# A change to a kernel

A Trainium2 kernel in Tile. Each change is traced through the code before it is run; then its result is given, and at the end why.

## The inputs

From the reference program:

~~~python
D_MODEL = 1024
BATCH = 1
SEQ = 1024
DEPTH = 1
DEC_BATCH = 8
DEC_SEQ = 8
PAST_LEN = 4096
PAGE_SIZE = 128
SSM_CH = 16
SSM_WIDTH = D_MODEL
SSM_GROUPS = SSM_WIDTH // SSM_CH
SSM_STATE = 64
HEAD_DIM = 64
HEADS_PER_GROUP = D_MODEL // 128
WINDOWS = (128, 512, 2048)
DILATIONS = (1, 4, 16)
N_ATTN_GROUPS = len(WINDOWS)
ATTN_WIDTH = N_ATTN_GROUPS * HEADS_PER_GROUP * HEAD_DIM
ATTN_OUT = HEADS_PER_GROUP * HEAD_DIM
PROJ_WIDTH = SSM_WIDTH + 3 * ATTN_WIDTH + 2 * D_MODEL
PEER_HEADS = 8
PEER_TOPK = 16
N_KEYS = 128
N_EXPERTS = N_KEYS * N_KEYS
PEER_HALF = 128
TOKEN_BLOCK = 128
EPS = 1e-6
kernel_name = "hybrid_s5_dilated_peer_decode_step"
~~~

The reference program's inputs, by name, type and shape:

~~~text
x_prompt: float32 [1, 1024, 1024]
x_sample: float32 [8, 8, 1024]
state_ssm_re: float32 [1, 8, 64, 64]
state_ssm_im: float32 [1, 8, 64, 64]
cache_kv_w128: float32 [1, 8, 128, 2, 8, 64]
cache_kv_w512: float32 [1, 8, 512, 2, 8, 64]
cache_kv_w2048: float32 [1, 8, 2048, 2, 8, 64]
g_mix: float32 [1, 1024]
w_in: float32 [1, 1024, 7680]
lam_re: float32 [1, 64, 64]
lam_im: float32 [1, 64, 64]
log_dt: float32 [1, 64]
b_re: float32 [1, 64, 64, 16]
b_im: float32 [1, 64, 64, 16]
c_re: float32 [1, 64, 16, 64]
c_im: float32 [1, 64, 16, 64]
d_skip: float32 [1, 64, 16]
w_glu_a: float32 [1, 1024, 1024]
w_glu_b: float32 [1, 1024, 1024]
w_attn_proj: float32 [1, 512, 1024]
w_out: float32 [1, 1024, 1024]
g_ffn: float32 [1, 1024]
w_qp: float32 [1, 1024, 2048]
sub_keys: float32 [1, 8, 2, 128, 128]
u_tab: float32 [1, 16384, 1024]
v_tab: float32 [1, 16384, 1024]
g_final: float32 [1024]
~~~

## The kernel

This version passes the check below. Parts that the changes do not touch are left out, as marked.

~~~python
from contextlib import ExitStack
import concourse.bass as bass
import concourse.tile as tile
from concourse import mybir
F32 = mybir.dt.float32
F32R = mybir.dt.float32r
I32 = mybir.dt.int32
U32 = mybir.dt.uint32
AF = mybir.ActivationFunctionType
ALU = mybir.AluOpType
AX = mybir.AxisListType
PSUM = bass.MemoryType.PSUM
DRAM = bass.MemoryType.DRAM
D = 1024
NEG = -1.0e30
LO = -3.0e38
DIL = (1, 4, 16)
EPS = 1e-6
NP, NT = (576, 512), (512, 576)
SPLITS = {512: ((0, 512),), 576: ((0, 288), (288, 576))}
TILES = {512: (0, 128, 256, 384), 576: (0, 128, 256, 384, 448)}
RATE = 1.9
WB = 3
# ... lines 24 to 35 stand in the diff
LOOK_AT = tuple(sum(LOOK_N[:i]) for i in range(4))
class Prog:
    def __init__(self, tc, a, stop=None):
        self.tc, self.nc, self.a, self.stop = tc, tc.nc, a, stop
        self.marks = []
        self.sides, self.inside, self.last = {}, False, None
    def mark(self, name):
        n = [i.name for i in self.nc.cur_bb.bb.instructions[-1:]]
        self.marks.append((name, int(n[0].split("-")[1]) + 1 if n else 0))
    def mm(self, out, lhsT, rhs, **kw):
        self.last = self.nc.tensor.matmul(out, lhsT=lhsT, rhs=rhs, **kw)
    def beside(self, name, gen, rate):
        self.sides[name] = [gen, rate, 0.0]
    def pace(self, name, rate):
        if name in self.sides:
            self.sides[name][1] = rate
    def tick(self, us):
        if self.inside:
            return
        for name in list(self.sides):
            s = self.sides[name]
            s[2] += us * s[1]
            while s[2] > 0 and name in self.sides:
                c = self.step(name)
                if name == "ahead":
                    us += c
    def step(self, name):
        s = self.sides[name]
        self.inside = True
        at = self.marks[-1][0]
        self.mark(name)
        c = next(s[0], None)
        self.mark(at)
        self.inside = False
        if c is None:
            del self.sides[name]
        else:
            s[2] -= c
        return c or 0.0
    def drain(self, name):
        while name in self.sides:
            c = self.step(name)
            if name == "ahead" and "gather" in self.sides:
                s = self.sides["gather"]
                s[2] += c * s[1]
                while s[2] > 0:
                    self.step("gather")
    def run_all(self, gen):
        for c in gen:
            self.tick(c)
    def after(self, inst):
        self.tc.add_manual_dep(inst.ins, self.last.ins.name, mybir.DependencyInfo(mybir.DependencyClass.NoSync, mybir.DependencyReason.DATA),
                               reason="pace")
        return inst
    def load_piece(self, src, n=1024, view=None):
        nc, wp = self.nc, self.wp
        raw = wp.tile([128, n], F32, name="wraw", tag="wraw", bufs=3)
# ... lines 93 to 99 left out
        return self.ps.tile([128, 512], F32, name="mm", tag="mm", bufs=5)
    def trt(self):
        return self.ps.tile([128, 512], F32, name="tr", tag="tr", bufs=2)
    def gemm_t(self, srcs, x, tiles, evac):
        nc = self.nc
        xh, xl = x
        p2 = [self.load_piece(s) for s in srcs]
        for ti, c0 in enumerate(tiles):
            ps = self.mmt()
            n = 0
            for dp in range(2):
                h, l = p2[dp]
                for d in range(4):
                    k = dp * 4 + d
                    w = slice(d * 256, d * 256 + 256)
                    for st, mv in ((xh, h), (xh, l), (xl, h)):
                        self.mm(ps[:, :256], st[:, k, c0:c0 + 128], mv[:, w], start=n == 0, stop=n == 23)
                        n += 1
            evac(ti, ps)
            yield 2.6
    def gemm_f(self, src, x, splits, nd=8, get=None):
        nc = self.nc
        xh, xl = x
        h, l = self.load_piece(src, nd * 128)
        out = []
        for c0, c1 in splits:
            ps = get() if get else self.mmt()
            n = 0
            for d in range(nd):
                w = slice(d * 128, d * 128 + 128)
                for st, mv in ((h, xh), (h, xl), (l, xh)):
                    self.mm(ps[:, :c1 - c0], st[:, w], mv[:, d, c0:c1], start=n == 0, stop=n == nd * 3 - 1)
                    n += 1
            out.append(ps)
        self.tick(0.64 * nd)
        return out
    def split(self, dh, dl, src, scale=1.0):
        nc = self.nc
        if scale == 1.0:
            nc.scalar.copy(dh, src)
            nc.vector.tensor_sub(dl, src, dh.bitcast(F32))
# ... lines 141 to 150 stand in the diff
        nc.vector.scalar_tensor_tensor(xn, xt, ss[:, 2:3], g[:rows], op0=ALU.mult, op1=ALU.mult)
        return xn
    def rsqrt(self, ss):
        v = self.nc.vector
        x, y, t = ss[:, 1:2], ss[:, 2:3], ss[:, 3:4]
        v.tensor_scalar(x, ss[:, 0:1], 1.0 / D, EPS, op0=ALU.mult, op1=ALU.add)
        v.tensor_scalar(t.bitcast(I32), x.bitcast(I32), 1, None, op0=ALU.logical_shift_right)
        v.tensor_copy(y, t.bitcast(I32))
# ... lines 159 to 165 stand in the diff
    def to_t(self, xn, rows, x, c0):
        nc = self.nc
        for b in range(2):
            ps = self.trt()
            v = ps.rearrange("p (d t) -> p d t", d=4)
            for d in range(4):
                k = (b * 4 + d) * 128
                nc.tensor.transpose(v[:, d, :rows], xn[:rows, k:k + 128], self.ident[:rows, :rows])
            self.split(x[0][:, b * 4:b * 4 + 4, c0:c0 + rows], x[1][:, b * 4:b * 4 + 4, c0:c0 + rows], v[:, :, :rows])
    def constants(self, cp):
        nc = self.nc
        self.ident = cp.tile([128, 128], F32, name="ident")
        nc.vector.memset(self.ident, 1.0)
        nc.gpsimd.affine_select(self.ident, self.ident, pattern=[[-1, 128]], compare_op=ALU.is_equal, fill=0.0,
                                base=0, channel_multiplier=1)
        self.mask = []
        for ty in range(2):
            m = cp.tile([128, 256], F32, name=f"mask{ty}")
            nc.vector.memset(m, 0.0)
            pv, cu = m[:, :128], m[:, 128:]
            nc.gpsimd.affine_select(cu, cu, pattern=[[-1, 128]], compare_op=ALU.is_ge, fill=NEG, base=0,
                                    channel_multiplier=1)
            if ty == 0:
                nc.gpsimd.affine_select(pv, pv, pattern=[[1, 128]], compare_op=ALU.is_ge, fill=NEG, base=0,
                                        channel_multiplier=-1)
            else:
                for x in (pv, cu):
                    nc.gpsimd.affine_select(x, x, pattern=[[-32, 4], [0, 32]], compare_op=ALU.is_ge, fill=NEG,
                                            base=0, channel_multiplier=1)
                    nc.gpsimd.affine_select(x, x, pattern=[[32, 4], [0, 32]], compare_op=ALU.is_ge, fill=NEG,
                                            base=31, channel_multiplier=-1)
            self.mask.append(m)
        self.io113 = cp.tile([128, sum(LOOK_N)], F32, name="io113")
        for o, m in zip(LOOK_AT, LOOK_MAX):
            at = 0
            for p in range(m):
                nb = m // (p + 1)
                nc.gpsimd.iota(self.io113[:, o:o + nb], pattern=[[1, nb]], base=at, channel_multiplier=0,
                               allow_small_or_imprecise_dtypes=True)
                at += 16 // (p + 1)
# ... lines 206 to 215 stand in the diff
            cp = es.enter_context(tc.tile_pool(name="consts", bufs=1))
            dp = self.dp = es.enter_context(tc.tile_pool(name="dram", bufs=1, space=DRAM))
            self.ps = es.enter_context(tc.tile_pool(name="ps", bufs=1, space=PSUM))
            self.wp = es.enter_context(tc.tile_pool(name="wp", bufs=1))
            self.cp = cp
            self.constants(cp)
            d = lambda n, s: dp.tile(s, F32, name=n)
            self.scr = []
            for h in range(2):
                self.scr.append(dict(
                    u=d(f"u_scr{h}", [NP[h], D]), q=d(f"q_scr{h}", [3, 128, 4, 512]), k=d(f"k_scr{h}", [3, 512, 512]),
# ... lines 227 to 240 left out
    def phases(self, es):
        tc, nc = self.tc, self.nc
        with tc.tile_pool(name="xp0", bufs=1) as xp, tc.tile_pool(name="pj0", bufs=1) as pj:
            x = self.xtiles(0, xp)
            self.run_all(self.inputs(0, x, pj))
            self.mark("proju0")
            self.run_all(self.project_u(0, x, pj))
            self.mark("setup")
            self.ssm_setup()
            self.sample_masks()
            self.mark("ssm0")
            self.ssm(0)
            self.mark("proj0")
# ... lines 254 to 260 stand in the diff
        self.peer_keys(0)
        self.pace("ahead", FILL[4])
# ... lines 263 to 270 stand in the diff
        self.mark("keys1")
# ... lines 272 to 279 stand in the diff
        yield from self.project(1, x, pj)
    def exp(self, pool, x, n):
        nc = self.nc
        v = nc.vector
        t = lambda nm, dt=F32: pool.tile([128, n], dt, name=nm, tag="exp" + nm, bufs=2)
        k, r, p = t("k"), t("r"), t("p")
        magic = 12582912.0
        v.tensor_scalar(k, x, 1.4426950408889634, magic, op0=ALU.mult, op1=ALU.add)
# ... lines 288 to 302 left out
    def ssm_setup(self):
        tc, nc, a = self.tc, self.nc, self.a
        v = nc.vector
        with tc.tile_pool(name="ssmset", bufs=1) as sp:
# ... lines 307 to 393 left out
            for hf in range(2):
                gs = slice(hf * 32, hf * 32 + 32)
                V = sp.tile([128, 32, 8, 16], F32, name="V", tag="V", bufs=1)
# ... lines 397 to 412 left out
                for j in range(8):
# ... lines 414 to 417 left out
                    st = sp.tile([128, 4, 128], F32, name="pst", tag="pst", bufs=2)
# ... lines 419 to 421 left out
                for j in range(8):
                    g0 = hf * 32 + 4 * j
                    ps = self.trt()
                    pv = ps.rearrange("p (g x) -> p g x", g=4)[:16]
# ... lines 426 to 428 left out
                    st = sp.tile([16, 4, 128], F32, name="kst", tag="kst", bufs=2)
# ... lines 430 to 434 left out
    def xtiles(self, h, xp):
        return xp.tile([128, 8, NP[h]], F32R, name="xnH"), xp.tile([128, 8, NP[h]], F32R, name="xnL")
    def inputs(self, h, x, xl):
# ... lines 438 to 440 left out
        g = xl.tile([128, D], F32, name="gmix")
        nc.sync.dma_start(g, a["g_mix"].to_broadcast([128, D]))
        for i in range(len(TILES[NP[h]])):
            rows = 128 if i < 4 else 64
            xt = xl.tile([128, D], F32, name="xt", tag="xt", bufs=nb)[:rows]
            nc.sync.dma_start(xt, a["xp"][h * 512 + i * 128:h * 512 + (i + 1) * 128] if i < 4 else a["xs"])
            xn = self.rms(xl, xt, g, bufs=nb)
            self.to_t(xn, rows, x, i * 128)
            yield 1.0
# ... lines 450 to 478 stand in the diff
            o = pj.tile([128, 256], F32, name="po", tag="po", bufs=4)
            rows = slice(0, 128) if ti < 4 else slice(64, 128)
            nc.scalar.copy(o[rows], ps[rows, :256])
            d = dst[ti * 128:(ti + 1) * 128, cols] if ti < 4 else dst_s[:, cols]
            nc.sync.dma_start(d, o[rows])
        return evac
    def project_u(self, h, x, pj):
# ... lines 486 to 490 left out
    def project(self, h, x, pj):
# ... lines 492 to 522 left out
        for g, n in enumerate((128, 512, 1024)):
# ... lines 524 to 528 left out
            if h == 0:
                nc.sync.dma_start(a[f"kvs{g}"][:, 0, :], self.ks[g])
                nc.sync.dma_start(a[f"kvs{g}"][:, 1, :], self.vs[g])
    def ssm(self, h):
        tc, nc, a, s = self.tc, self.nc, self.a, self.scr[h]
        sm = h == 0
        nk = 64 + 8 * sm
        ng = 8 if h else 16
        v = nc.vector
        with tc.tile_pool(name=f"ssm{h}", bufs=1) as sp:
# ... lines 539 to 545 stand in the diff
            else:
                v.tensor_copy(X[:, o], self.hfin)
            urow = s["u"].rearrange("(k t) c -> k t c", t=8)
            for q in range(64 // ng):
                uk = big("uk")[:nk].rearrange("k (s c) -> k s c", s=8)
                nc.sync.dma_start(uk, urow[:, :, q * 16 * ng:(q + 1) * 16 * ng])
                ug = big("ug")[:nk].rearrange("k (g s c) -> k g s c", g=ng, s=8)
                nc.scalar.copy(ug, uk[:, ::-1, :].rearrange("k s (g c) -> k g s c", g=ng))
                P = big("P").rearrange("p (g n) -> p g n", g=ng)
                nc.sync.dma_start(P, self.Pd[:, q * ng:q * ng + ng])
                for j0 in range(0, ng, 4):
# ... lines 557 to 562 left out
                    ps = self.trt()
                    pv = ps[:, :4 * nk].rearrange("p (g k) -> p g k", g=4)
                    for j in range(4):
                        self.mm(pv[:, j, :], P[:, j0 + j, :], U[:, g0 + j, :], start=True, stop=True)
                    nc.scalar.copy(X[:, o + 1:o + 65, g0:g0 + 4].rearrange("p k g -> p g k"), pv[:, :, nk - 64:])
                    if sm:
                        nc.scalar.copy(X[:, 73:81, g0:g0 + 4].rearrange("p k g -> p g k"), pv[:, :, 0:8])
                self.tick(SSMT[0])
            a8 = sp.tile([128, 8, 2, 64], F32, name="a8")
# ... lines 572 to 589 stand in the diff
            for i in range(1, 8):
                step(xv[:, i], xv[:, i - 1], one, [128, 8, 64])
                self.tick(SSMT[1])
# ... lines 593 to 601 stand in the diff
            else:
                v.tensor_copy(self.hfin, X[:, 72])
                step(X[:, 73:81], X[:, 0:8], one, [128, 8, 64])
                nc.sync.dma_start(a["ssm_s"], X[:, 73:81])
            hrow = [self.scr[i]["hs"].rearrange("(k t) c -> k t c", t=8) for i in range(2)]
            for q in range(64 // ng):
                M = big("M").rearrange("p (g x) -> p g x", g=ng)
                nc.sync.dma_start(M, self.Mx[:, q * ng:q * ng + ng, :])
                Q = big("Q").rearrange("p (g x) -> p g x", g=ng)
                nc.sync.dma_start(Q, self.Qd[:, q * ng:q * ng + ng, :])
                Y = big("Y")[:nk].rearrange("k (t c) -> k t c", t=8)
                for j0 in range(0, ng, 4):
                    ps = self.trt()
                    pv = ps[:nk].rearrange("k (g x) -> k g x", g=4)
                    for j in range(4):
                        gl = j0 + j
# ... lines 618 to 622 left out
                cols = slice(q * 16 * ng, (q + 1) * 16 * ng)
                if sm:
                    nc.sync.dma_start(hrow[1][0:8, :, cols], Y[0:8])
                    nc.sync.dma_start(hrow[0][:, :, cols], Y[8:72])
                else:
                    nc.sync.dma_start(hrow[1][8:72, :, cols], Y)
                self.tick(SSMT[2])
    def nat(self, x, g, i):
        if g == 0:
            return x[..., i * 128:(i + 1) * 128]
        if g == 1:
            return x[..., i:512:4]
        return None
# ... lines 636 to 706 stand in the diff
        hps = slice(2 * hf, 2 * hf + 2)
        cols = slice(256 * hf, 256 * hf + 256)
        kT = ap.tile([128, 2, (4 + 4 * h) * 128], F32, name="kT", tag="kT", bufs=2)
        V = ap.tile([128, 4 + 4 * h, 256], F32, name="V", tag="V", bufs=2)
        q = ap.tile([128, 2, 512], F32, name="q", tag="q", bufs=2)
        ctx.update(kT=kT, V=V, q=q)
        nc.sync.dma_start(q, s["q"][g, :, hps])
        def load(dst, src, j0, step):
            sl = dst[:, j0:j0 + 3 * step + 1:step, :]
# ... lines 716 to 719 left out
            else:
                sv = src.rearrange("(l i r) f -> r l i f", i=4, r=4)
# ... lines 722 to 724 left out
        if h:
            sa = self.scr[0]
# ... lines 727 to 734 left out
        for i in range(4):
# ... lines 736 to 744 left out
            ps = self.trt()
            for hp in range(2):
                nc.tensor.transpose(ps[:, hp * 128:(hp + 1) * 128], kn[:, hp * 128:(hp + 1) * 128], self.ident)
            nc.scalar.copy(kT[:, :, own[i] * 128:(own[i] + 1) * 128], ps[:, :256].rearrange("p (a k) -> p a k", a=2))
            if h == 0:
                nc.sync.dma_start(self.kT[g, :, hps, i * 128:(i + 1) * 128], kT[:, :, own[i] * 128:(own[i] + 1) * 128])
    def attn_scores(self, h, ap, ctx, i, stat):
        nc = self.nc
        v = nc.vector
        g, hf, kT, q = ctx["g"], ctx["hf"], ctx["kT"], ctx["q"]
# ... lines 755 to 761 stand in the diff
            for h2 in range(2):
                rows = slice(h2 * 64, h2 * 64 + 64)
                pv = pss[h2][:, hp * 256:hp * 256 + nk]
                self.mm(pv, q[rows, hp, i * 128:(i + 1) * 128], kT[rows, hp, k0:k0 + nk], start=True, stop=True)
        for h2 in range(2):
            for hp in range(2):
                pv = pss[h2][:, hp * 256:hp * 256 + nk]
                hd = 2 * hp + h2
                v.tensor_tensor_reduce(sm[:, hd, 256 - nk:], pv, mask[:, 256 - nk:], 1.0, LO,
                                       ALU.add, ALU.max, stat[:, i, 0, 4 * hf + hd:4 * hf + hd + 1])
        v.tensor_scalar(stat[:, i, 2, 4 * hf:4 * hf + 4], stat[:, i, 0, 4 * hf:4 * hf + 4], -0.125, None, op0=ALU.mult)
        for hd in range(4):
            c = slice(4 * hf + hd, 4 * hf + hd + 1)
            nc.scalar.activation(sm[:, hd, 256 - nk:], sm[:, hd, 256 - nk:], AF.Exp, scale=0.125,
                                 bias=stat[:, i, 2, c], accum_out=stat[:, i, 1, c])
        self.tick(ATICK)
    def attend(self, h, ap, ctx, i, oT):
        nc = self.nc
        v = nc.vector
        g, hf, V, sm = ctx["g"], ctx["hf"], ctx["V"], ctx[i]
        hps = slice(2 * hf, 2 * hf + 2)
        k0 = ctx["k0"][i]
        nk = (ctx["own"][i] + 1) * 128 - k0
        po = self.mmt()
        js = range(2 if nk == 256 else 1)
        for hp in range(2):
            ps = self.trt()
            for h2 in range(2):
                for j in js:
                    c = 256 - nk + j * 128
                    nc.tensor.transpose(ps[:, (h2 * 2 + j) * 128:(h2 * 2 + j + 1) * 128],
                                        sm[:, 2 * hp + h2, c:c + 128], self.ident)
            pt = ap.tile([128, 512], F32, name="pt", tag="pt", bufs=3)
            copy = nc.scalar.copy if hp else v.tensor_copy
            if nk == 256:
                copy(pt, ps)
            else:
                w = lambda x: x.rearrange("p (a b k) -> p a b k", a=2, b=2)[:, :, 0, :]
                copy(w(pt), w(ps))
            for j in js:
                for h2 in range(2):
                    rows = slice(h2 * 64, h2 * 64 + 64)
                    self.mm(po[rows, hp * 128:(hp + 1) * 128],
                            V[:, k0 // 128 + j, (2 * hp + h2) * 64:(2 * hp + h2 + 1) * 64],
                            pt[:, (h2 * 2 + j) * 128:(h2 * 2 + j + 1) * 128], start=j == 0, stop=j == len(js) - 1)
        pov = po[:, :256].rearrange("p (a t) -> p a t", a=2)
        if g < 2:
            nc.scalar.copy(self.nat(oT[g][:, hps], g, i), pov)
        else:
            for hp in range(2):
                nc.scalar.copy(oT[g][:, 2 * hf + hp].rearrange("p (l r) -> p r l", r=16)[:, 4 * i:4 * i + 4, :],
                               pov[:, hp].rearrange("p (r l) -> p r l", r=4))
        self.tick(ATICK)
    def sample_masks(self):
        tc, nc = self.tc, self.nc
        v = nc.vector
        with tc.tile_pool(name="sm", bufs=1) as sp:
# ... lines 819 to 877 left out
    def sample_attention(self, sp):
# ... lines 879 to 953 left out
        def values(bp, sc):
            vn = sp.tile([128, 3, 512], F32, name="vn", tag="vn", bufs=1)[:16]
            nc.sync.dma_start(vn, self.vs[:, bp * 16:(bp + 1) * 16, :].rearrange("g t f -> t g f"))
            S = sp.tile([128, 432], F32, name="S", tag="S", bufs=1)
# ... lines 958 to 978 left out
            for c in range(16):
# ... lines 980 to 982 left out
                for qd in range(4):
                    cols = slice(qd * 32, qd * 32 + 32)
# ... lines 985 to 994 left out
            for h2 in range(2):
                rows = slice(h2 * 64, h2 * 64 + 64)
                src = ps[rows, :128].rearrange("p (b a h t) -> p b a h t", b=2, a=4, h=2)
                nc.scalar.copy(oa[rows, :, bp * 16:bp * 16 + 16].rearrange("p a (b t) -> p b a t", b=2), src[:, :, :, h2, :])
        for bp in range(4):
            sc = yield from scores(bp)
            values(bp, sc)
            yield 16.0
        nc.sync.dma_start(self.oa, oa)
    def glu(self, h, attn, mix):
# ... lines 1005 to 1011 stand in the diff
                t = gp.tile([128, D], F32, name="hsn", tag="hsn", bufs=1 + h)[:rows]
                nc.sync.dma_start(t, s["hs"][u0 + i * 128:u0 + (i + 1) * 128] if i < 4 else s["hs"][0:64])
                self.to_t(t, rows, hs, i * 128)
            for f in range(8):
                tg = gp.tile([128, 2, NT[h]], F32, name="tg", tag="tg", bufs=2)
                nc.sync.dma_start(tg[:, 0], s["sg"][f])
                nc.sync.dma_start(tg[:, 1], s["sg"][8 + f])
                tb = gp.tile([128, NT[h]], F32, name="tb", tag="tb", bufs=2)
                for ps, (c0, c1) in zip(self.gemm_f(a["w_b"][f], hs, SPLITS[NT[h]]), SPLITS[NT[h]]):
                    nc.scalar.activation(tb[:, c0:c1], ps[:, :c1 - c0], AF.Tanh, scale=0.5)
                for ps, (c0, c1) in zip(self.gemm_f(a["w_a"][f], hs, SPLITS[NT[h]]), SPLITS[NT[h]]):
                    v.scalar_tensor_tensor(tb[:, c0:c1], tb[:, c0:c1], 1.0, ps[:, :c1 - c0], op0=ALU.add, op1=ALU.mult)
                v.scalar_tensor_tensor(tb, tg[:, 0], 1.0, tb, op0=ALU.add, op1=ALU.mult)
                for ps, (c0, c1) in zip(self.gemm_f(a["w_ap"][f], attn, SPLITS[NT[h]], nd=4), SPLITS[NT[h]]):
# ... lines 1026 to 1047 stand in the diff
        nt = NT[h]
# ... lines 1049 to 1069 stand in the diff
                self.pace(*(("gather", RATES[2]) if h else ("ahead", FILL[2])))
                sv = [kp.tile([128, 16, 16], F32, name=f"sv{i}") for i in range(ntl)]
                si = [kp.tile([128, 16, 16], U32, name=f"si{i}") for i in range(ntl)]
                for c in range(16):
                    qp = kp.tile([128, nt], F32, name="qp", tag="qp", bufs=2)
                    keys = kp.tile([128, 128], F32, name="keys", tag="keys", bufs=3)
# ... lines 1076 to 1090 stand in the diff
                self.pace(*(("gather", RATES[3]) if h else ("ahead", FILL[3])))
                for i in range(ntl):
                    rows = 128 if i < 4 else 64
                    self.choose(kp, h, i, rows, sv[i], si[i], self.io113)
                    self.tick(30.0)
                    if h == 0 and i == GO[0]:
                        self.beside("gather", self.gather(), GO[1])
# ... lines 1098 to 1101 left out
            if h:
                self.mark("dense")
                self.pace("gather", RATES[4])
                dn = es2.enter_context(tc.tile_pool(name="dn", bufs=1, side="right"))
                acc = self.dense(dn, da, x)
# ... lines 1107 to 1112 stand in the diff
        v.max_index(oi[:, 0:8], o[:, 0:8], src)
        v.match_replace(rest, o[:, 0:8], src, LO)
        v.max(o[:, 8:16], rest)
        v.max_index(oi[:, 8:16], o[:, 8:16], rest)
    def choose(self, kp, h, i, rows, sv, si, io):
        nc = self.nc
        v = nc.vector
        R = rows
        sif = kp.tile([128, 8, 2, 16], F32, name="sif", tag="sif", bufs=1)[:R]
        v.tensor_copy(sif, si[:R].rearrange("t (h p) k -> t h p k", p=2))
# ... lines 1123 to 1138 left out
        for hh in range(8):
            rest = kp.tile([128, 50], F32, name="rest2", tag="rest2", bufs=3)[:R]
            self.top16(best[:, hh], pos[:, hh], cand[:, hh], rest)
        posf = kp.tile([128, 8, 16], F32, name="posf", tag="posf", bufs=2)[:R]
        v.tensor_copy(posf, pos)
        eid = kp.tile([128, 8, 16], F32, name="eid", tag="eid", bufs=2)[:R]
        for q in range(8):
            o, n = LOOK_AT[q // 2], LOOK_N[q // 2]
            ks = slice(2 * q, 2 * q + 2)
            eq = kp.tile([128, 8, 2, 50], F32, name="eq", tag="eq", bufs=2 - h)[:R, :, :, :n]
            sh = [R, 8, 2, n]
# ... lines 1150 to 1156 stand in the diff
        z = kp.tile([128, 8], F32, name="gz", tag="gz", bufs=2)[:R]
        v.tensor_reduce(z, gate, axis=AX.X, op=ALU.add)
        v.reciprocal(z, z)
        pool, nb = (kp, 2) if h else (self.cp, 4)
        gf = pool.tile([128, 128], F32, name="gf", tag="gf", bufs=nb)
        v.tensor_mul(gf[:R].rearrange("t (h k) -> t h k", h=8), gate, z.unsqueeze(2).to_broadcast([R, 8, 16]))
        ef = pool.tile([128, 128], F32, name="ef", tag="ef", bufs=nb)
        v.tensor_copy(ef[:R], eid.rearrange("t h k -> t (h k)"))
        self.peer[h, i] = (gf, ef)
    def gates(self, kp, i, rows, between):
# ... lines 1167 to 1169 left out
        R = rows
# ... lines 1171 to 1176 left out
        ps = self.trt()
# ... lines 1178 to 1200 left out
        for ps, (c0, c1) in zip(self.gemm_f(a["uT"][i], x, SPLITS[576], get=self.trt), SPLITS[576]):
# ... lines 1202 to 1254 left out
        for _ in range(LAST):
# ... lines 1256 to 1266 left out
    def dense_out(self, acc):
        tc, nc, a = self.tc, self.nc, self.a
        v = nc.vector
        with tc.tile_pool(name="fin", bufs=1) as fp:
            g = fp.tile([128, D], F32, name="gfin")
            nc.sync.dma_start(g, a["g_final"].to_broadcast([128, D]))
            for i in range(5):
                R = 128 if i < 4 else 64
                r0 = 512 + i * 128
                x3 = fp.tile([128, D], F32, name="x3", tag="x3", bufs=2)[:R]
                nc.sync.dma_start(x3, self.x2[r0:r0 + R])
                for b in range(2):
                    ps = self.mmt()
# ... lines 1280 to 1286 stand in the diff
        self.strips = gp.tile([128, NS, 2, 63], F32, name="strips")
        nc.gpsimd.memset(self.strips, 0.0)
        yield RATE
        self.gw = {}
# ... lines 1291 to 1302 left out
    def gather_u(self, i):
        nc, a, gp = self.nc, self.a, self.gp
        v = nc.vector
        gf, ef = self.peer[0, i]
        xn = gp.tile([128, D], F32, name="gxn", tag="gxn", bufs=1)
# ... lines 1308 to 1310 left out
        ps = self.trt()
# ... lines 1312 to 1317 left out
            row = gp.tile([128, D], F32, name="row", tag="row", bufs=RB)
# ... lines 1319 to 1332 left out
        ps = self.trt()
# ... lines 1334 to 1338 left out
        nc, a, gp = self.nc, self.a, self.gp
        v = nc.vector
        wT, eT = self.gw[i]
        for hf in range(2):
# ... lines 1343 to 1347 left out
                    row = gp.tile([128, D], F32, name="row", tag="row", bufs=RB)
# ... lines 1349 to 1370 left out
            x3 = gp.tile([128, D], F32, name="x3", tag="row", bufs=RB)[:64]
            nc.sync.dma_start(x3, self.x2[r0:r0 + 64])
            sh = gp.tile([64, 512], F32, name="sh", tag="sh", bufs=1)
# ... lines 1374 to 1426 left out
    sp = r["ssm_p"].reshape(2, 64, 64).transpose(0, 2, 1).reshape(2, 1, 1, 64, 64)
# ... lines 1428 to 1450 left out
~~~

## The check

Each version is built for the chip and then run in the instruction-level simulator with its race detector on. The run must end, and the outputs must be finite and agree with the reference within bounds. A version can fail by a data race, a semaphore race, a deadlock, NaN or inf, wrong values, a read of memory that it has not written, or a refusal by the build. The simulator fills memory that was never written with NaN and refuses most reads of bytes that still belong to an earlier tile. Tile gives a tile its slot at its first write; tiles of one tag take their slots in the order in which the code first writes them, while other ready work may be reordered; a deadlock over slots is found when the kernel is built.

## Change 1, to the kernel above

~~~diff
--- before.py
+++ after.py
@@ -24,12 +24,12 @@
 AB = 7
 LAST = 0
 ATICK = 2.8
-LAG, SMB = 1, 3
-FILL = (1.1, 2.0, 0.0, 0.9, 1.5)
+LAG, SMB = 1, 4
+FILL = (1.1, 1.5, 0.0, 0.8, 1.5)
 RATES = (0.7, 1.1, 0.8, 0.5, 0.9)
 RB = 8
-GO = (0, 0.3, 0.8)
-SSMT = (4.0, 1.5, 4.0)
+GO = (0, 0.2, 0.4)
+SSMT = (1.0, 3.0, 4.0)
 NS = 3
 LOOK_MAX = (4, 8, 12, 16)
 LOOK_N = tuple(sum(m // (p + 1) for p in range(m)) for m in LOOK_MAX)
@@ -141,10 +141,10 @@
         else:
             nc.scalar.mul(dh, src, scale)
             nc.vector.scalar_tensor_tensor(dl, src, scale, dh.bitcast(F32), op0=ALU.mult, op1=ALU.subtract)
-    def rms(self, pool, xt, g, tag="xn", bufs=2):
+    def rms(self, pool, xt, g, tag="xn", bufs=2, xpool=None):
         nc = self.nc
         rows = xt.shape[0]
-        xn = pool.tile([128, D], F32, name="xn", tag=tag, bufs=bufs)[:rows]
+        xn = (xpool or pool).tile([128, D], F32, name="xn", tag=tag, bufs=bufs)[:rows]
         ss = pool.tile([128, 4], F32, name="ss", tag="ss", bufs=4)[:rows]
         nc.scalar.activation(xn, xt, AF.Square, accum_out=ss[:, 0:1])
         self.rsqrt(ss)
@@ -159,7 +159,7 @@
         v.tensor_scalar(y, y, -1.0, 1597463007.0, op0=ALU.mult, op1=ALU.add)
         v.tensor_copy(t.bitcast(I32), y)
         v.tensor_copy(y, t)
-        for _ in range(4):
+        for _ in range(3):
             v.tensor_mul(t, y, y)
             v.scalar_tensor_tensor(t, t, -0.5, x, op0=ALU.mult, op1=ALU.mult)
             v.scalar_tensor_tensor(y, t, 1.5, y, op0=ALU.add, op1=ALU.mult)
@@ -206,10 +206,16 @@
                 o += nb
         self.i128 = cp.tile([128, 128], F32, name="i128")
         nc.gpsimd.iota(self.i128, pattern=[[1, 128]], base=0, channel_multiplier=0, allow_small_or_imprecise_dtypes=True)
-        self.sel = cp.tile([8, 4, 128], F32, name="sel")
-        nc.vector.memset(self.sel, 1.0)
-        nc.gpsimd.affine_select(self.sel, self.sel, pattern=[[-2, 4], [-1, 2], [0, 64]], compare_op=ALU.is_equal,
-                                fill=0.0, base=0, channel_multiplier=1)
+        self.sel = cp.tile([128, 4, 128], F32, name="sel")
+        nc.vector.memset(self.sel, 0.0)
+        self.quart = cp.tile([128, 4], F32, name="quart")
+        nc.vector.memset(self.quart, 0.0)
+        for r in range(4):
+            nc.vector.memset(self.quart[r * 32:r * 32 + 8, r:r + 1], 1.0)
+            x = self.sel[r * 32:r * 32 + 8]
+            nc.vector.memset(x, 1.0)
+            nc.gpsimd.affine_select(x, x, pattern=[[-2, 4], [-1, 2], [0, 64]], compare_op=ALU.is_equal, fill=0.0, base=0,
+                                    channel_multiplier=1)
     def run(self):
         tc, nc, a = self.tc, self.nc, self.a
         with ExitStack() as es:
@@ -254,7 +260,6 @@
             self.run_all(self.project(0, x, pj))
         if self.stop == "project":
             return
-        self.es1 = ExitStack()
         self.mix(0)
         self.mark("keys0")
         self.gp = es.enter_context(tc.tile_pool(name="gp", bufs=1))
@@ -263,8 +268,6 @@
         self.pace("gather", GO[2])
         self.mark("ssm1")
         self.ssm(1)
-        self.drain("ahead")
-        self.es1.close()
         if self.stop == "phase1a":
             return
         self.mix(1)
@@ -272,8 +275,11 @@
         self.peer_keys(1)
         self.mark("rest")
         self.drain("gather")
+    def right(self, name):
+        es = ExitStack()
+        return es, es.enter_context(self.tc.tile_pool(name=name, bufs=1, side="right"))
     def ahead(self):
-        xp, pj = (self.es1.enter_context(self.tc.tile_pool(name=n, bufs=1, side="right")) for n in ("xp1", "pj1"))
+        xp, pj = self.ahd1
         x = self.xtiles(1, xp)
         yield from self.inputs(1, x, pj)
         yield from self.project_u(1, x, pj)
@@ -450,29 +456,39 @@
     def mix(self, h):
         tc, nc = self.tc, self.nc
         nt = NT[h]
+        if h == 0:
+            self.attn_ahead(0)
         with tc.tile_pool(name=f"at{h}", bufs=1) as ap:
             attn = (ap.tile([128, 4, nt], F32R, name="atH"), ap.tile([128, 4, nt], F32R, name="atL"))
             self.mark(f"attn{h}")
             if h == 0:
-                with tc.tile_pool(name="sa", bufs=1, side="right") as sp:
+                with tc.tile_pool(name="sa", bufs=1) as sp:
                     self.beside("samples", self.sample_attention(sp), FILL[0])
                     self.attention(h, attn)
                     self.drain("samples")
-                self.beside("ahead", self.ahead(), 0.0)
             else:
                 self.pace("gather", RATES[0])
-                self.attention(h, attn)
                 oa = ap.tile([128, 4, 64], F32, name="oa")
                 nc.sync.dma_start(oa, self.oa)
                 self.split(attn[0][:, :, 512:], attn[1][:, :, 512:], oa)
+                self.attention(h, attn)
+                self.pace("gather", RATES[1])
             with tc.tile_pool(name=f"mx{h}", bufs=1) as mp:
                 mix = (mp.tile([128, 8, nt], F32R, name="mixH"), mp.tile([128, 8, nt], F32R, name="mixL"))
-                if h:
-                    self.pace("gather", RATES[1])
                 self.mark(f"glu{h}")
                 self.glu(h, attn, mix)
+                if h == 0:
+                    self.es1 = ExitStack()
+                    self.ahd1 = [self.es1.enter_context(tc.tile_pool(name=n, bufs=1, side="right")) for n in ("xp1", "pj1")]
+                    self.beside("ahead", self.ahead(), 0.0)
                 self.mark(f"wout{h}")
-                self.w_out(h, mix)
+                self.espx, px = self.right(f"px{h}")
+                self.xf = (px.tile([128, 8, nt], F32R, name="x2H"), px.tile([128, 8, nt], F32R, name="x2L"))
+                self.esx2, xp = self.right(f"x2p{h}")
+                g = xp.tile([128, D], F32, name="gffn")
+                nc.sync.dma_start(g, self.a["g_ffn"].to_broadcast([128, D]))
+                x2 = self.w_out(h, mix, xp)
+        self.x2sb = xp, g, x2
     def evac_to(self, pj, dst, dst_s, cols):
         nc = self.nc
         def evac(ti, ps):
@@ -539,7 +555,7 @@
             U = sp.tile([128, 64, nk], F32, name="U")
             o = 8 * sm
             X = sp.tile([128, 65 + 2 * o, 64], F32, name="X")
-            big = lambda nm: sp.tile([128, 128 * ng], F32, name=nm, tag="big", bufs=5)
+            big = lambda nm: sp.tile([128, 128 * ng], F32, name=nm, tag="big", bufs=5 - h)
             if sm:
                 nc.sync.dma_start(X[:, 0:8], a["h0"].rearrange("p (b g) -> p b g", b=8))
                 v.memset(X[:, o], 0.0)
@@ -572,18 +588,22 @@
             nc.sync.dma_start(a8, self.a8)
             lo, hi = slice(0, 64), slice(64, 128)
             def step(c, p, a, sh):
-                n = 64 * sh[1] if len(sh) == 3 else 64 if len(sh) == 2 else 896
-                t1, t2 = (sp.tile([128, 1024], F32, name="st", tag="st", bufs=2)[:, :n] for _ in range(2))
+                n = 64 * sh[1] if len(sh) == 3 else 64 if len(sh) == 2 else 448
+                t1, t2 = (sp.tile([128, 512], F32, name="st", tag="st", bufs=2)[:, :n] for _ in range(2))
                 if len(sh) == 3:
                     t1, t2 = (t.rearrange("p (x g) -> p x g", g=64) for t in (t1, t2))
                 if len(sh) == 4:
-                    t1, t2 = (t.rearrange("p (x y g) -> p x y g", x=8, g=16) for t in (t1, t2))
+                    t1, t2 = (t.rearrange("p (x y g) -> p x y g", x=8, g=8) for t in (t1, t2))
                 w = lambda x: x.to_broadcast([x.shape[0]] + sh[1:])
                 v.tensor_mul(t1, w(p), w(a[0]))
                 v.tensor_mul(t2[lo], w(p[hi]), w(a[1][hi]))
                 v.tensor_mul(t2[hi], w(p[lo]), w(a[1][lo]))
                 v.tensor_add(c, c, t1)
-                v.tensor_add(c, c, t2)
+                self.last = v.tensor_add(c, c, t2)
+            if h:
+                self.drain("ahead")
+                self.es1.close()
+                self.attn_ahead(1)
             xv = X[:, o + 1:o + 65].rearrange("p (j i) g -> p i j g", i=8)
             xb = X[:, o:o + 64].rearrange("p (j i) g -> p j i g", i=8)
             one = [a8[:, 0, x].unsqueeze(1) for x in range(2)]
@@ -593,9 +613,9 @@
             for j in range(8):
                 step(X[:, o + 8 * j + 8], X[:, o + 8 * j], [a8[:, 7, x] for x in range(2)], [128, 64])
                 self.tick(SSMT[1])
-            for gs in range(0, 64, 16):
-                g = slice(gs, gs + 16)
-                step(xb[:, :, 1:8, g], xb[:, :, 0:1, g], [a8[:, None, 0:7, x, g] for x in range(2)], [128, 8, 7, 16])
+            for gs in range(0, 64, 8):
+                g = slice(gs, gs + 8)
+                step(xb[:, :, 1:8, g], xb[:, :, 0:1, g], [a8[:, None, 0:7, x, g] for x in range(2)], [128, 8, 7, 8])
                 self.tick(SSMT[1])
             if not sm:
                 nc.sync.dma_start(a["ssm_p"], X[:, 64])
@@ -636,71 +656,88 @@
     def attention(self, h, attn):
         tc, nc, a, s = self.tc, self.nc, self.a, self.scr[h]
         v = nc.vector
-        with tc.tile_pool(name=f"an{h}", bufs=1) as ap:
-            oT = [ap.tile([128, 4, 512], F32, name=f"oT{g}") for g in range(3)]
-            st = [ap.tile([8, 2, 512], F32, name=f"st{g}") for g in range(3)]
-            ctx = []
-            for g in range(3):
-                if g == 0:
-                    own = [i + (1 if h else 0) for i in range(4)]
-                    prev = [own[i] - 1 if own[i] > 0 else None for i in range(4)]
-                else:
-                    own = [2 * i + 1 if h else i for i in range(4)]
-                    prev = [2 * i if h else None for i in range(4)]
-                k0 = [(own[i] if prev[i] is None else prev[i]) * 128 for i in range(4)]
-                for hf in range(2):
-                    ctx.append(dict(g=g, hf=hf, own=own, k0=k0, step=2 if (g and h) else 1))
+        with tc.tile_pool(name=f"an{h}", bufs=1) as an:
+            al, ctx = self.al, self.actx
+            oT = [an.tile([128, 4, 512], F32, name=f"oT{g}") for g in range(3)]
+            st = [an.tile([128, 2, 128], F32, name=f"st{g}") for g in range(3)]
             def finish(n):
                 c = ctx[n // 4]
                 g = c["g"]
-                self.attend(h, ap, c, n % 4, oT)
+                self.attend(h, al, c, n % 4, oT)
                 if n % 8 != 7:
                     return
                 for j in range(2):
-                    ps = self.trt()
+                    pv = self.trt()[:, :128]
                     for i in range(4):
-                        self.mm(ps[:8, i * 128:(i + 1) * 128], stats[g][:, i, j, :], self.ident, start=True, stop=True)
-                    r = DIL[g]
-                    v.tensor_copy(st[g][:, j].rearrange("p (l r) -> p r l", r=r),
-                                  ps[:8, :].rearrange("p (r l) -> p r l", r=r))
+                        x = stats[g][:, i, j, :]
+                        for r in range(4):
+                            if g == 1:
+                                if i == r:
+                                    self.mm(pv[r * 32:r * 32 + 32, :], x, self.ident, start=True, stop=True, tile_position=(0, r * 32))
+                                continue
+                            m, o = ((self.ident[:, r::4], pv[:, i * 32:i * 32 + 32]) if g == 0 else
+                                    (self.ident[:, r * 32:r * 32 + 32], pv[:, i::4]))
+                            self.mm(o[r * 32:r * 32 + 32], x, m, start=True, stop=True, tile_position=(0, r * 32))
+                    v.tensor_copy(st[g][:, j], pv)
             stats = {}
-            self.attn_load(h, ap, ctx[0])
+            es = ExitStack()
+            self.sp = es.enter_context(tc.tile_pool(name=f"as{h}", bufs=1))
             for n in range(24):
                 c = ctx[n // 4]
                 if n % 8 == 0:
-                    stats[c["g"]] = ap.tile([128, 4, 3, 8], F32, name="stat", tag="stat", bufs=2)
+                    x = stats[c["g"]] = al.tile([128, 4, 3, 32], F32, name="stat", tag="stat", bufs=2)
+                    v.memset(x, 1.0)
                 if n % 4 == 1 and n < 20:
-                    self.attn_load(h, ap, ctx[n // 4 + 1])
-                self.attn_scores(h, ap, c, n % 4, stats[c["g"]])
+                    self.attn_load(h, al, ctx[n // 4 + 1])
+                self.attn_scores(h, al, c, n % 4, stats[c["g"]])
                 if n >= LAG:
                     finish(n - LAG)
             for n in range(24 - LAG, 24):
                 finish(n)
+            es.close()
+            self.esal.close()
             add = v.tensor_add
-            mx = ap.tile([128, 512], F32, name="mx", tag="pt", bufs=3)[:8]
-            z = ap.tile([128, 512], F32, name="z", tag="pt", bufs=3)[:8]
-            t = ap.tile([128, 512], F32, name="t", tag="pt", bufs=3)[:8]
-            v.tensor_max(mx, st[0][:, 0], st[1][:, 0])
-            v.tensor_max(mx, mx, st[2][:, 0])
+            cb = es.enter_context(tc.tile_pool(name=f"cb{h}", bufs=1))
+            mx, z, t = (cb.tile([128, 128], F32, name=n) for n in ("mx", "z", "t"))
+            m = [st[g][:, 0] for g in range(3)]
+            v.tensor_max(mx, m[0], m[1])
+            v.tensor_max(mx, mx, m[2])
             for g in range(3):
-                v.tensor_sub(st[g][:, 0], st[g][:, 0], mx)
-                nc.scalar.activation(st[g][:, 0], st[g][:, 0], AF.Exp, scale=0.125)
-                if g == 0:
-                    v.tensor_mul(z, st[g][:, 0], st[g][:, 1])
-                else:
-                    v.tensor_mul(t, st[g][:, 0], st[g][:, 1])
-                    v.tensor_add(z, z, t)
+                v.tensor_sub(m[g], m[g], mx)
+                nc.scalar.activation(m[g], m[g], AF.Exp, scale=0.125)
+                v.tensor_mul(t if g else z, m[g], st[g][:, 1])
+                if g:
+                    add(z, z, t)
             v.reciprocal(z, z)
             for g in range(3):
-                v.tensor_mul(st[g][:, 0], st[g][:, 0], z)
+                v.tensor_mul(m[g], m[g], z)
+            wt = [cb.tile([128, 128, 4], F32, name=f"wt{g}") for g in range(3)]
+            for g in range(3):
+                v.tensor_mul(wt[g], m[g].unsqueeze(2).to_broadcast([128, 128, 4]),
+                             self.quart[:, None, :].to_broadcast([128, 128, 4]))
             for hp in range(4):
                 for g in range(3):
                     ps = self.mmt()
-                    nc.tensor.matmul(ps, lhsT=self.sel[:, hp, :], rhs=st[g][:, 0], start=True, stop=True)
+                    nc.tensor.matmul(ps, lhsT=self.sel[:, hp, :], rhs=wt[g].rearrange("p l r -> p (l r)"), start=True, stop=True)
                     v.tensor_mul(oT[g][:, hp], oT[g][:, hp], ps)
                 add(oT[0][:, hp], oT[0][:, hp], oT[1][:, hp])
                 add(oT[0][:, hp], oT[0][:, hp], oT[2][:, hp])
                 self.split(attn[0][:, hp, 0:512], attn[1][:, hp, 0:512], oT[0][:, hp])
+            es.close()
+    def attn_ahead(self, h):
+        self.esal, self.al = self.right(f"al{h}")
+        self.actx = []
+        for g in range(3):
+            if g == 0:
+                own = [i + (1 if h else 0) for i in range(4)]
+                prev = [own[i] - 1 if own[i] > 0 else None for i in range(4)]
+            else:
+                own = [2 * i + 1 if h else i for i in range(4)]
+                prev = [2 * i if h else None for i in range(4)]
+            k0 = [(own[i] if prev[i] is None else prev[i]) * 128 for i in range(4)]
+            for hf in range(2):
+                self.actx.append(dict(g=g, hf=hf, own=own, k0=k0, step=2 if (g and h) else 1))
+        self.attn_load(h, self.al, self.actx[0])
     def attn_load(self, h, ap, ctx):
         nc, s = self.nc, self.scr[h]
         g, hf, own, step = ctx["g"], ctx["hf"], ctx["own"], ctx["step"]
@@ -755,7 +792,7 @@
         mask = self.mask[1 if g == 2 else 0]
         k0 = ctx["k0"][i]
         nk = (ctx["own"][i] + 1) * 128 - k0
-        sm = ap.tile([128, 4, 256], F32, name="sm", tag="sm", bufs=SMB)
+        sm = self.sp.tile([128, 4, 256], F32, name="sm", tag="sm", bufs=SMB)
         ctx[i] = sm
         pss = [self.mmt(), self.mmt()]
         for hp in range(2):
@@ -1005,7 +1042,7 @@
         tc, nc, a, s = self.tc, self.nc, self.a, self.scr[h]
         v = nc.vector
         u0 = 64 * h
-        with tc.tile_pool(name=f"gl{h}", bufs=1) as gp:
+        with tc.tile_pool(name=f"gl{h}", bufs=1, side="right") as gp:
             hs = (gp.tile([128, 8, NT[h]], F32R, name="hsH"), gp.tile([128, 8, NT[h]], F32R, name="hsL"))
             for i in range(len(TILES[NT[h]])):
                 rows = 128 if i < 4 else 64
@@ -1026,22 +1063,25 @@
                     v.scalar_tensor_tensor(tg[:, 1, c0:c1], tg[:, 1, c0:c1], 1.0, ps[:, :c1 - c0], op0=ALU.add, op1=ALU.mult)
                 v.scalar_tensor_tensor(tb, tb, 0.5, tg[:, 1], op0=ALU.mult, op1=ALU.add)
                 self.split(mix[0][:, f], mix[1][:, f], tb, 0.5)
-    def w_out(self, h, mix):
-        tc, nc, a = self.tc, self.nc, self.a
-        v = nc.vector
-        with tc.tile_pool(name=f"wo{h}", bufs=1) as op:
-            for b in range(4):
-                cols = slice(b * 256, b * 256 + 256)
-                def evac(ti, ps):
-                    rows = slice(0, 128) if ti < 4 else slice(64, 128)
-                    r0 = h * 512 + ti * 128 if ti < 4 else 0
-                    src = a["xp"][r0:r0 + 128, cols] if ti < 4 else a["xs"][:, cols]
-                    xr = op.tile([128, 256], F32, name="xr", tag="xr", bufs=4)
-                    nc.sync.dma_start(xr[rows], src)
-                    v.tensor_add(xr[rows], xr[rows], ps[rows, :256])
-                    d0 = r0 if ti < 4 else 1024
-                    nc.sync.dma_start(self.x2[d0:d0 + (128 if ti < 4 else 64), cols], xr[rows])
-                self.run_all(self.gemm_t([a["w_out"][b, i] for i in range(2)], mix, TILES[NT[h]], evac))
+    def w_out(self, h, mix, xp):
+        nc, a = self.nc, self.a
+        v = nc.vector
+        x2 = []
+        for i in range(len(TILES[NT[h]])):
+            x2.append(xp.tile([128, D], F32, name=f"x2{i}"))
+            r0 = h * 512 + i * 128
+            nc.sync.dma_start(*((x2[i], a["xp"][r0:r0 + 128]) if i < 4 else (x2[i][64:128], a["xs"])))
+        for b in range(4):
+            cols = slice(b * 256, b * 256 + 256)
+            def evac(ti, ps):
+                rows = slice(0, 128) if ti < 4 else slice(64, 128)
+                o = x2[ti][rows, cols]
+                v.tensor_add(o, o, ps[rows, :256])
+                if b == 3:
+                    r0 = h * 512 + ti * 128 if ti < 4 else 1024
+                    nc.sync.dma_start(self.x2[r0:r0 + (128 if ti < 4 else 64)], x2[ti][rows])
+            self.run_all(self.gemm_t([a["w_out"][b, i] for i in range(2)], mix, TILES[NT[h]], evac))
+        return x2
     def peer_keys(self, h):
         tc, nc, a = self.tc, self.nc, self.a
         v = nc.vector
@@ -1049,21 +1089,17 @@
         ntl = len(TILES[NT[h]])
         es2 = ExitStack()
         self.pace(*(("gather", RATES[2]) if h else ("ahead", FILL[1])))
-        with tc.tile_pool(name=f"px{h}", bufs=1) as px, ExitStack() as es:
-            x = (px.tile([128, 8, nt], F32R, name="x2H"), px.tile([128, 8, nt], F32R, name="x2L"))
-            with tc.tile_pool(name=f"pl{h}", bufs=1) as xl:
-                g = xl.tile([128, D], F32, name="gffn")
-                nc.sync.dma_start(g, a["g_ffn"].to_broadcast([128, D]))
-                for i in range(ntl):
-                    rows = 128 if i < 4 else 64
-                    r0 = h * 512 + i * 128 if i < 4 else 1024
-                    xt = xl.tile([128, D], F32, name="xt", tag="xt", bufs=2)[:rows]
-                    nc.sync.dma_start(xt, self.x2[r0:r0 + rows])
-                    xn = self.rms(xl, xt, g)
-                    if h == 0:
-                        nc.sync.dma_start(self.xn2[r0:r0 + rows], xn)
-                    self.to_t(xn, rows, x, i * 128)
-                    self.tick(4.0)
+        x, (xp, g, x2) = self.xf, self.x2sb
+        with ExitStack() as es:
+            for i in range(ntl):
+                rows = 128 if i < 4 else 64
+                r0 = h * 512 + i * 128 if i < 4 else 1024
+                xn = self.rms(xp, x2[i][128 - rows:], g[128 - rows:], "wraw", 3, self.wp)
+                if h == 0:
+                    nc.sync.dma_start(self.xn2[r0:r0 + rows], xn)
+                self.to_t(xn, rows, x, i * 128)
+                self.tick(4.0)
+            self.esx2.close()
             if h:
                 da = es.enter_context(tc.tile_pool(name="da", bufs=1))
             with tc.tile_pool(name=f"pk{h}", bufs=1, side="right") as kp:
@@ -1076,15 +1112,17 @@
                     nc.sync.dma_start(keys, a["keys"][:, c])
                     for ps, (c0, c1) in zip(self.gemm_f(a["w_qp"][c], x, SPLITS[NT[h]]), SPLITS[NT[h]]):
                         nc.scalar.copy(qp[:, c0:c1], ps[:, :c1 - c0])
+                    pvs = []
                     for i in range(ntl):
                         rows = 128 if i < 4 else 64
                         if i % 4 == 0:
                             ps = self.trt()
-                        pv = ps[:rows, (i % 4) * 128:(i % 4) * 128 + 128]
-                        self.mm(pv, qp[:, i * 128:i * 128 + rows], keys, start=True, stop=True)
-                        o, oi = sv[i][:rows, c], si[i][:rows, c]
+                        pvs.append(ps[:rows, (i % 4) * 128:(i % 4) * 128 + 128])
+                        self.mm(pvs[i], qp[:, i * 128:i * 128 + rows], keys, start=True, stop=True)
+                    for i in range(ntl):
+                        rows = 128 if i < 4 else 64
                         rest = kp.tile([128, 128], F32, name="rest", tag="rest", bufs=3)[:rows]
-                        self.top16(o, oi, pv, rest)
+                        self.top16(sv[i][:rows, c], si[i][:rows, c], pvs[i], rest)
                     self.tick(6.0)
                     if h and c % 2:
                         self.early(da, x)
@@ -1107,6 +1145,7 @@
         if h:
             self.dense_out(acc)
             es2.close()
+        self.espx.close()
     def top16(self, o, oi, src, rest):
         v = self.nc.vector
         v.max(o[:, 0:8], src)
@@ -1150,7 +1189,7 @@
             v.tensor_tensor(eq, posf[:, :, ks, None].to_broadcast(sh), io[:R, None, None, o:o + n].to_broadcast(sh),
                             op=ALU.is_equal)
             v.tensor_mul(eq, eq, cid[:, :, None, o:o + n].to_broadcast(sh))
-            v.tensor_reduce(eid[:, :, ks], eq, axis=AX.X, op=ALU.add)
+            self.last = v.tensor_reduce(eid[:, :, ks], eq, axis=AX.X, op=ALU.add)
         gate = kp.tile([128, 8, 16], F32, name="gate", tag="gate", bufs=2)[:R]
         v.tensor_sub(gate, best, best[:, :, 0:1].to_broadcast([R, 8, 16]))
         nc.scalar.activation(gate, gate, AF.Exp)
@@ -1280,7 +1319,7 @@
                     for k in range(4):
                         nc.tensor.transpose(ps[:R, k * 128:(k + 1) * 128], acc[:, b * 4 + k, i * 128:i * 128 + R], self.ident)
                     v.tensor_add(x3[:, b * 512:(b + 1) * 512], x3[:, b * 512:(b + 1) * 512], ps[:R])
-                xn = self.rms(fp, x3, g)
+                xn = self.rms(fp, x3, g, "wraw", 3, self.wp)
                 nc.sync.dma_start(a["yp"][r0:r0 + R] if i < 4 else a["ys"], xn)
     def gather(self):
         nc, gp = self.nc, self.gp
~~~

### Trace

1. The hunks, in order.
- Constants: `SMB` 3→4; `FILL`, `GO`, `SSMT` pacing.
- `rms`: `xn` may come from `xpool`.
- `rsqrt`: three Newton trips.
- `constants`: `sel` becomes [128,4,128]; new `quart` [128,4]; memsets and `affine_select` at partitions r*32..r*32+7.
- `phases`: `es1` creation, drain and close move out.
- `right`, `ahead`: right-side pool helper; `ahd1`.
- `mix`: `attn_ahead(0)`; `sa` moves left; `oa` split earlier; pools `xp1`, `pj1`, `px`, `x2p` open on the right.
- `ssm`: `big` bufs 5−h; `st` 512 wide; drain and `attn_ahead(1)` inside `ssm(1)`; groups of 8.
- `attention`: `st` [128,2,128]; column-tiled matmuls into `tr`; `stat` 32 wide; pools `as`, `cb`; `wt`.
- `attn_ahead`, `attn_scores`: pool `al`; `sm` from `self.sp`.
- `glu`: pool on the right.
- `w_out`: `x2` tiles stay in SBUF.
- `peer_keys`: `rms` on `x2[i][128 - rows:]` into tag `wraw`; `top16` after the matmuls; `espx.close()`.
- `choose`: `self.last`. `dense_out`: `xn` in `wraw`.

2. The `rms` call in `peer_keys`, with real numbers. For h=0, `NT[0]`=512 and `ntl`=4, so rows=128 and `x2[i][0:]`, `g[0:]` start at partition 0. For h=1, `NT[1]`=576 and `ntl`=5. Trips i=0..3 match h=0. At i=4, rows=64, so `xt` is `x2[4][64:]` and `g` is `gffn[64:]`, both on partitions 64..127. `w_out` did write those: `(x2[i][64:128], a["xs"])`, then `tensor_add(o, o, ps[rows, :256])` with `rows = slice(64, 128)` for b=0..3. The read is covered.

3. Where do the other operands of `rms` lie on that trip? `xn = ...tile([128, D])[:rows]` and `ss = pool.tile([128, 4])[:rows]` start at partition 0 and span 0..63. The last line is `nc.vector.scalar_tensor_tensor(xn, xt, ss[:, 2:3], g[:rows], ...)`. `xt` starts at 64, `g[:64]` of `gffn[64:]` starts at 64, and the pointer scalar `ss[:, 2:3]` lies in SBUF (pool `x2p1`) at partition 0. The Trainium skill, VectorE: DVE Perf Modes, states that the compiler back end compares the start partitions of the SBUF inputs of `scalar_tensor_tensor`, the pointer scalar among them, and refuses with NCC_IBIR297 when they differ; only a pointer scalar in PSUM escapes. Here they are 64, 0, 64. Before the change `xt` was reloaded from `self.x2` into `[:rows]`, so all three stood at 0. The two tensor inputs were aligned by slicing `g`, but `ss` was not. This instruction is refused, on every schedule.

4. An earlier instruction on that trip, `nc.scalar.activation(xn, xt, AF.Square, accum_out=ss[:, 0:1])`, reads partitions 64..127 and writes 0..63. Whether ScalarE accepts that shift the Trainium skill does not say; it could only add a second refusal.

5. The new statistics matmuls. `x = stats[g][:, i, j, :]` is [128,32], so the output has 32 partitions, `o[r*32:r*32+32]`, with `tile_position=(0, r*32)`. The Trainium skill, TensorE: Matmul & The Clock Gate, requires the column position to equal the output's start partition: 0, 32, 64, 96 agree. All use row tile 0.
- g=0: out[c,l] is the statistic of token i*128+4l+r, stored at quadrant r, column i*32+l, that is L=token//4.
- g=1: tile i holds tokens 4l+i (`x[..., i:512:4]`), stored in quadrant i, column l.
- g=2: row r*32+l of tile i is token 16l+4i+r, per the `r=16` view in `attend`; token//4 = 4l+i, which `pv[:, i::4]` addresses.
All three layouts are [token%4, token//4], and each covers 128×128 of `pv` before `tensor_copy`.

6. Does `start=True` on each matmul spoil neighbours in the bank? Each is a single group with start and stop; clearing bits leaves data, and nothing accumulates afterwards. The values stand.

7. Columns 8..31 of `stat`: `v.memset(x, 1.0)` writes the whole tile at n=0, 8, 16, before `attn_scores` fills columns 0..7. On the spare partitions m=1, m−mx=0, exp=1, z=3, reciprocal finite. `sel` is 0 there from `memset(self.sel, 0.0)`, so finite times zero enters the sum. No NaN arises. With bufs=2, the tile of g=2 at n=16 takes g=0's slot, last read in `finish(7)` at n=8.

8. The combine. `wt[g][p,l,r] = m[p,l]·quart[p,r]`, flattened to column 4l+r = token. `sel[r*32+c, hp, h2*64+x]` is 1 where c = 2hp+h2, provided the channel index counts from the slice start; the skill does not settle that for r>0, which leaves a possible wrong value. All VectorE inputs here start at partition 0, and N=512 fills one bank.

9. `ssm` shapes. 8·7·8 = 448 equals the new constant; the three-dim case gives 64·8 = 512, which fits `[128, 512]`. `big` at h=1 has 4 slots: the first loop holds uk, ug, P, the last M, Q, Y, three each as printed. Lines 557–562 and 618–622 are left out. In `step`, `p[hi]` pairs with `a[1][hi]`, both at 64.

10. Moved reads. `attn_load(1, ctx[0])` reads `q`, `k` scratch of h=1; `self.drain("ahead")` stands above `attn_ahead(1)`, so `project(1)` is traced first. `self.oa` is written in `sample_attention`, drained in `mix(0)`. `self.x2` is stored at b==3 after all four column blocks are added.

11. Pool order on the right. h=0 opens xp1, pj1, px0, x2p0; `esx2.close()`, pk0, `espx.close()` and later `es1.close()` unwind in reverse order. `al0` closes in `attention` before `gl0` opens. At h=1: al1 closes, gl1, px1, x2p1 closes, pk1, dn, `es2.close()`, `espx.close()`. The order holds. `x2p1` takes 6×4 KiB plus the small `ss` slots and `px1` 2×18 KiB per partition; the total cannot be formed from the printed lines.

12. Tag `wraw`, bufs=3, 4 KiB per partition as before. `xn` is written and read by `to_t` or a DMA before any `tick`, so no later `load_piece` holds a slot that it waits on. In `dense_out`, `x3`, `g`, `ss` all start at 0.

13. `top16` after the matmuls: at h=1, i=0 and i=4 take the two `tr` slots; their readers, the `top16` calls, need only `rest`, `sv` and `si`, and `tick(6.0)` follows them. No cycle forms.

14. `rsqrt`: the seed errs by about 3.5%; trips give 1.8e-3, 5e-6, then fp32 rounding. Three suffice.

15. Weighing. The layouts, slots and reads close. The channel index of step 8 is only a possible wrong value and would be met at run time. The mismatch of step 3 is certain and is met at the build, before any simulation. The forecast is a refusal of the `scalar_tensor_tensor` in `rms` for h=1, i=4.

Verdict before the run: the build refuses it (chance of passing: 12 in 100).

### Result

The version passed the check.

## Why change 1 passed

A near version failed with a data race:

~~~text
PsumBankConflict: PSUM bank conflict (core 0): PE WRITE(mm_8315) and the earlier PE WRITE(mm_8315) both use PSUM bank 6, partitions 0-31, and nothing orders them: the earlier instruction is PE instruction #4958 and engine PE is only synchronized with PE instructions through #4952. PSUM collision: two Tensor Engine matmuls from different row tiles (stationary operands at SBUF partitions 0 and 32, tiling mode 32x128) write the same PSUM bank quadrant (partitions 0-127 and 0-127) without ordering. The PE array runs different row tiles of one tiling mode concurrently; on trn2 this is NRT error 1004 (PSUM_COLLISION) at 4 or more fp32 columns per matmul and silently wrong sums at 1-2 columns.
[cut]
~~~

From that version to this one (the hunks that bear on the fault; one other is left out):

~~~diff
--- before.py
+++ after.py
@@ -208,7 +208,11 @@
         nc.gpsimd.iota(self.i128, pattern=[[1, 128]], base=0, channel_multiplier=0, allow_small_or_imprecise_dtypes=True)
         self.sel = cp.tile([128, 4, 128], F32, name="sel")
-        nc.vector.memset(self.sel, 1.0)
+        nc.vector.memset(self.sel, 0.0)
+        self.quart = cp.tile([128, 4], F32, name="quart")
+        nc.vector.memset(self.quart, 0.0)
         for r in range(4):
+            nc.vector.memset(self.quart[r * 32:r * 32 + 8, r:r + 1], 1.0)
             x = self.sel[r * 32:r * 32 + 8]
+            nc.vector.memset(x, 1.0)
             nc.gpsimd.affine_select(x, x, pattern=[[-2, 4], [-1, 2], [0, 64]], compare_op=ALU.is_equal, fill=0.0, base=0,
                                     channel_multiplier=1)
@@ -707,15 +712,17 @@
             for g in range(3):
                 v.tensor_mul(m[g], m[g], z)
+            wt = [cb.tile([128, 128, 4], F32, name=f"wt{g}") for g in range(3)]
+            for g in range(3):
+                v.tensor_mul(wt[g], m[g].unsqueeze(2).to_broadcast([128, 128, 4]),
+                             self.quart[:, None, :].to_broadcast([128, 128, 4]))
             for hp in range(4):
                 for g in range(3):
                     ps = self.mmt()
-                    for r in range(4):
-                        q = slice(r * 32, r * 32 + 8)
-                        nc.tensor.matmul(ps[:, r::4], lhsT=self.sel[q, hp, :], rhs=st[g][q, 0], start=True, stop=True,
-                                         tile_position=(r * 32, 0))
+                    nc.tensor.matmul(ps, lhsT=self.sel[:, hp, :], rhs=wt[g].rearrange("p l r -> p (l r)"), start=True, stop=True)
                     v.tensor_mul(oT[g][:, hp], oT[g][:, hp], ps)
                 add(oT[0][:, hp], oT[0][:, hp], oT[1][:, hp])
                 add(oT[0][:, hp], oT[0][:, hp], oT[2][:, hp])
                 self.split(attn[0][:, hp, 0:512], attn[1][:, hp, 0:512], oT[0][:, hp])
+            es.close()
     def attn_ahead(self, h):
         self.esal, self.al = self.right(f"al{h}")
~~~

The riskiest new access is the broadcast of the softmax weights in `attention`, now that `st[g]` keeps token%4 in four quadrants.

The near version issued four matmuls per `ps`, with `lhsT=self.sel[q, hp, :]`, `tile_position=(r * 32, 0)` and output `ps[:, r::4]`: four row tiles writing one bank on all 128 partitions. The message reports stationary operands at partitions 0 and 32, tiling mode 32x128, bank 6, tile mm_8315; with operands at `r * 32` these are r=0 and r=1. The rule stands in the message and in the Trainium skill, PSUM — Partial Sum Buffer: different row tiles may not write one bank at once, and software must order them. The two agree.

The passing version leaves one writer per bank: `nc.tensor.matmul(ps, lhsT=self.sel[:, hp, :], rhs=wt[g].rearrange("p l r -> p (l r)"), start=True, stop=True)`, K=128 and N=128·4=512. The interleave moves to VectorE: `quart` zeroes `wt[g][p, l, r]` unless p lies in r*32..r*32+7. The contraction now spans all 128 partitions; `memset(self.sel, 0.0)` and `quart` both zero the spare ones, and `v.memset(x, 1.0)` on `stat` keeps them finite.

The printed hunks of that diff do not touch the statistics matmuls with `tile_position=(0, r * 32)`. They are column tiles of row tile 0 on disjoint quadrants, which that page allows.

The trace in hindsight. Step 3 went wrong: "This instruction is refused, on every schedule." The start partitions 64, 0, 64 are counted rightly, and the Trainium skill, VectorE: DVE Perf Modes, does state that the compiler back end refuses such an instruction. The page and the result disagree: this build accepted it, and why is not shown. The step assumed that the check's build applies that verifier rule, and step 15 called it "certain". No printed line proved acceptance, but the same page pointed to it: its `hold_next` models exactly a pointer scalar in another quadrant than an input as running on the chip. The result calls for doubt, not certainty. The passing version has this mismatch; on the chip it is not run.

Step 4's partition shift was accepted too. Step 8's open channel index closed in the simulator only. Step 8 missed that its single matmul is what avoids the row-tile collision.

To carry over. Where several matmuls with K of at most 32 (here 8) at different `tile_position` rows write one PSUM tile, check whether they share a bank and quadrant; column tiles on disjoint quadrants are allowed, unordered row tiles of one tiling mode collide. A `scalar_tensor_tensor` whose SBUF pointer scalar starts in another quadrant than its tensors was accepted by this build, so that mismatch is a doubt to weigh, not a certain refusal.
